# A change to a kernel

A Trainium2 kernel in Tile. Each change is traced through the code before it is run; then its result is given, and at the end why.

## The inputs

From the reference program:

~~~python
D_MODEL = 2048
BATCH = 1
SEQ = 256
DEPTH = 2
HEAD_DIM = 64
SGU_WIDTH = D_MODEL // 2
N_SGU_HEADS = SGU_WIDTH // HEAD_DIM
SGU_HEAD_DIM = SGU_WIDTH // N_SGU_HEADS
CHUNK = 128
ATTN_WIDTH = D_MODEL - SGU_WIDTH
N_Q_HEADS = ATTN_WIDTH // HEAD_DIM
N_KV_HEADS = 4
GROUP = N_Q_HEADS // N_KV_HEADS
WINDOW = 128
BLOCK = 128
NUM_BUCKETS = 32
MAX_DISTANCE = 128
IN_WIDTH = 2 * SGU_WIDTH + N_Q_HEADS * HEAD_DIM + 2 * N_KV_HEADS * HEAD_DIM
D_FF = -(-8 * D_MODEL // (3 * 256)) * 256
EPS = 1e-6
NEG_INF = -1e30
kernel_name = "hybrid_sgu_swa_sink_trunk"
_drawn_inputs = setup_inputs
def setup_inputs(seed: int = 0) -> dict:
    key = jax.random.key(seed)
    ks = jax.random.split(key, 20)
    f32 = jnp.float32
    nrm = lambda k, shape, sc: jax.random.normal(k, shape, f32) * sc
    gain = lambda k, shape: 1.0 + 0.02 * jax.random.normal(k, shape, f32)
    return {
        "x": jax.random.normal(ks[0], (BATCH, SEQ, D_MODEL), f32),
        "rel_bias": nrm(ks[1], (NUM_BUCKETS, N_Q_HEADS), 0.1),
        "norm1_g": gain(ks[2], (DEPTH, D_MODEL)),
        "w_in": nrm(ks[3], (DEPTH, D_MODEL, IN_WIDTH), D_MODEL ** -0.5),
        "sgu_norm_g": gain(ks[4], (DEPTH, N_SGU_HEADS, SGU_HEAD_DIM)),
        "sgu_w": nrm(ks[5], (DEPTH, N_SGU_HEADS, CHUNK, CHUNK), CHUNK ** -0.5),
        "sgu_b": gain(ks[6], (DEPTH, N_SGU_HEADS, CHUNK)),
        "q_norm_g": gain(ks[7], (DEPTH, HEAD_DIM)),
        "k_norm_g": gain(ks[8], (DEPTH, HEAD_DIM)),
        "sinks": nrm(ks[9], (DEPTH, N_Q_HEADS), 0.5),
        "out_norm_a": gain(ks[10], (DEPTH, SGU_WIDTH)),
        "out_norm_b": gain(ks[11], (DEPTH, ATTN_WIDTH)),
        "w_out": nrm(ks[12], (DEPTH, D_MODEL, D_MODEL), D_MODEL ** -0.5),
        "norm2_g": gain(ks[13], (DEPTH, D_MODEL)),
        "w_gate": nrm(ks[14], (DEPTH, D_MODEL, D_FF), D_MODEL ** -0.5),
        "w_up": nrm(ks[15], (DEPTH, D_MODEL, D_FF), D_MODEL ** -0.5),
        "w_down": nrm(ks[16], (DEPTH, D_FF, D_MODEL), D_FF ** -0.5),
    }
def setup_inputs(seed=0):
    import zlib
    import numpy as np
    out = dict(_drawn_inputs(seed))
    spreads = {}
    factors = {'sgu_norm_g': 7.437,
     'sgu_b': 4.959,
     'q_norm_g': 4.72,
     'k_norm_g': 4.646,
     'out_norm_a': 3.962,
     'out_norm_b': 3.755,
     'norm2_g': 3.852,
     'sinks': 5.55}
    for name, (base, spread) in spreads.items():
        noise = np.random.default_rng([zlib.crc32(name.encode()), seed]).standard_normal(out[name].shape)
        drawn = base * np.exp(spread * noise) if base else spread * noise
        out[name] = __import__('jax').numpy.asarray(drawn.astype(out[name].dtype))
    for name, factor in factors.items():
        out[name] = (out[name] * factor).astype(out[name].dtype)
    return out
~~~

## The kernel

This version passes the check below.

~~~python
import itertools
import math
from contextlib import ExitStack
import numpy as np
import concourse.bass as bass
import concourse.tile as tile
from concourse import mybir
from concourse.masks import make_identity
from concourse._compat import with_exitstack
F32 = mybir.dt.float32
F32R = mybir.dt.float32r
BF16 = mybir.dt.bfloat16
AF = mybir.ActivationFunctionType
ALU = mybir.AluOpType
AX = mybir.AxisListType
PSUM = bass.MemoryType.PSUM
DRAM = bass.MemoryType.DRAM
P = 128
D = 2048
SEQ = 256
NTOK = SEQ // P
L = 2
HD = 64
NH = 16
NKV = 4
GRP = NH // NKV
WIN = 128
NBUCKET = 32
MAXDIST = 128
SW = 1024
DFF = 5632
NB = 512
KT = D // P
EPS = 1e-6
NEG = -1e30
NI = 3584 // NB
NFF = DFF // NB
ND = D // NB
S_BLOCKS = (1, 2, 3, 4, 5, 6, 7, 8, 9, 10)
STD_ORDER = (
    ("gu", 0), ("down", (0, 1)), ("down", (2, 3)), ("down", (4, 5)), ("down", (6, 7)),
    ("down", (8, 9)), ("down", (10,)),
)
STD_SHARE = 0.61
RL = 512
WARM = 12
C_G1 = 0
C_G2 = C_G1 + KT
C_GA = C_G2 + KT
C_GB = C_GA + KT // 2
C_SB = C_GB + KT // 2
C_SK = C_SB + NH
C_QG = C_SK + NH
C_KG = C_QG + 1
C_L = C_KG + 1
@with_exitstack
def trunk(ctx, tc, x, xt, w_in, w_out, w_gate, w_up, w_down, sgu_w, sgu_g, consts,
          rel_bias, onehot, radd, out):
    nc = tc.nc
    cp = ctx.enter_context(tc.tile_pool(name="cp", bufs=1))
    wp = ctx.enter_context(tc.tile_pool(name="wp", bufs=1))
    tp = ctx.enter_context(tc.tile_pool(name="tp", bufs=8))
    zp = ctx.enter_context(tc.tile_pool(name="zp", bufs=9))
    ap = ctx.enter_context(tc.tile_pool(name="ap", bufs=2))
    sp = ctx.enter_context(tc.tile_pool(name="sp", bufs=4))
    dp = ctx.enter_context(tc.tile_pool(name="dp", bufs=1, space=DRAM))
    pa = ctx.enter_context(tc.tile_pool(name="pa", bufs=4, space=PSUM))
    pd = ctx.enter_context(tc.tile_pool(name="pd", bufs=2, space=PSUM))
    pm = ctx.enter_context(tc.tile_pool(name="pm", bufs=2, space=PSUM))
    def f(t):
        return t.bitcast(F32)
    def raw_load(src, parts=1):
        raw = wp.tile([P, 2, NB], F32, tag="raw", name="raw", bufs=6)
        n = 2 // parts
        for i in range(parts):
            nc.sync.dma_start(raw[:, i * n : (i + 1) * n, :], src[:, i * n : (i + 1) * n, :])
        return raw
    def split2(raw):
        wh = wp.tile([P, 2, NB], F32R, tag="wh", name="wh", bufs=4)
        wl = wp.tile([P, 2, NB], F32R, tag="wl", name="wl", bufs=4)
        step = 2 if clock[0] > 1 else 1
        for j in range(0, 2, step):
            src = raw[:, j : j + step, :]
            nc.scalar.copy(wh[:, j : j + step, :], src)
            nc.vector.tensor_tensor(
                wl[:, j : j + step, :], src, f(wh[:, j : j + step, :]), ALU.subtract
            )
        return wh, wl
    clock = [0]
    serial = itertools.count()
    pending = []
    def later(delay, fn):
        pending.append((clock[0] + delay, next(serial), fn))
    def tick(w=1.0):
        clock[0] += w
        due = sorted((e for e in pending if e[0] <= clock[0]), key=lambda e: e[:2])
        pending[:] = [e for e in pending if e[0] > clock[0]]
        for e in due:
            e[2]()
    def new_acc(pool=pa, tag="acc"):
        return [pool.tile([P, NB], F32, tag=tag, name=f"{tag}{t}") for t in range(NTOK)]
    turns = itertools.count()
    def small_ps(shape, name):
        pool, tag = ((pm, "sm"), (pd, "dacc"))[next(turns) % 2]
        return pool.tile(shape, F32, tag=tag, name=name)
    def mm3(acc, ah, al, wh, wl, first, last):
        nc.tensor.matmul(acc, ah, wh, start=first, stop=False)
        nc.tensor.matmul(acc, ah, wl, start=False, stop=False)
        nc.tensor.matmul(acc, al, wh, start=False, stop=last)
    def unit(src, acts, acc, first, last):
        raw = raw_load(src, 2 if clock[0] < 4 else 1)
        wh, wl = split2(raw)
        for j in range(2):
            act, aj = acts[j]
            for t in range(NTOK):
                ts = slice(t * P, (t + 1) * P)
                mm3(
                    acc[t], act[:, 0, aj, ts], act[:, 1, aj, ts], wh[:, j, :], wl[:, j, :],
                    first and j == 0, last and j == 1,
                )
        tick()
    def product(srcs, pairs):
        acc = new_acc()
        n = len(srcs)
        for i, src in enumerate(srcs):
            unit(src, [(pairs[i], 0), (pairs[i], 1)], acc, i == 0, i == n - 1)
        return acc
    cst = cp.tile([P, L, C_L], F32, tag="cst", name="cst")
    nc.sync.dma_start(cst, consts)
    junk = cp.tile([P, NB], BF16, tag="junk", name="junk")
    nc.vector.memset(junk, 1.0)
    heat = small_ps([P, NB], "heat")
    for i in range(WARM):
        nc.tensor.matmul(heat, junk[:, :P], junk, start=i == 0, stop=i == WARM - 1)
    mhalf = cp.tile([P, 16], F32, tag="mhalf", name="mhalf")
    nc.vector.memset(mhalf, -0.5)
    tab = cp.tile([P, 16], F32, tag="tab", name="tab")
    nc.scalar.copy(tab, mhalf)
    ident = cp.tile([P, P], F32, tag="ident", name="ident")
    make_identity(nc, ident)
    def small(shape, name):
        return sp.tile(shape, F32, tag=name, name=name)
    anchor = [None]
    def inv_rms(ss, n, width):
        ms = small([P, n], f"ms{n}")
        nc.vector.tensor_scalar(ms, ss, 1.0 / width, EPS, ALU.mult, ALU.add)
        r = small([P, n], f"ir{n}")
        anchor[0] = nc.gpsimd.tensor_tensor(r, ms, mhalf[:, :n], ALU.pow)
        return r
    def split_gain(ps, lay, col, tag):
        pair = tp.tile([P, 2, 2, SEQ], F32R, tag=tag, name=tag)
        for j in range(2):
            g = cst[:, lay, col + j : col + j + 1]
            nc.scalar.activation(pair[:, 0, j, :], ps[:, j, :], AF.Copy, scale=g)
            nc.vector.scalar_tensor_tensor(
                pair[:, 1, j, :], ps[:, j, :], g, f(pair[:, 0, j, :]), ALU.mult, ALU.subtract
            )
        return pair
    def transpose_pair(blocks, ps=None):
        ps = small_ps([P, 2, SEQ], "ps_t") if ps is None else ps
        for j in range(2):
            for t in range(NTOK):
                nc.tensor.transpose(
                    ps[:, j, t * P : (t + 1) * P], blocks[t][:, j * P : (j + 1) * P], ident
                )
        return ps
    def sum_sq(dst, src):
        nc.scalar.activation(junk[:, : src.free_size()], src, AF.Square, accum_out=dst)
    def finish_rms(ss, width):
        tot = small([P, 1], "tot")
        nc.vector.tensor_reduce(tot, ss, AX.X, ALU.add)
        return inv_rms(tot, 1, width)
    def head_inv(z, n):
        sq = zp.tile([P, NB], F32, tag="z", name="sq")
        nc.vector.tensor_tensor(sq[:, : n * HD], z, z, ALU.mult)
        ss = small([P, n], f"hs{n}")
        nc.vector.tensor_reduce(
            ss, sq[:, : n * HD].rearrange("p (h d) -> p h d", d=HD), AX.X, ALU.add
        )
        return inv_rms(ss, n, HD)
    def bc(a, n):
        return a.unsqueeze(2).to_broadcast([P, a.shape[1], n])
    xres = cp.tile([P, NTOK, D], F32, tag="xres", name="xres")
    rdram = dp.tile([NH, P, SEQ], F32, tag="rdram", name="rdram")
    pairs1 = []
    ss1 = [small([P, ND], "ss4") for t in range(NTOK)]
    def first_pair(p, pairs=pairs1):
        xr = zp.tile([P, 2, SEQ], F32, tag="z", name="xr")
        nc.sync.dma_start(xr, xt[:, 2 * p : 2 * p + 2, :])
        pairs.append(split_gain(xr, 0, C_G1 + 2 * p, "hT"))
    def load_x(t, h, ss=ss1):
        c = slice(h * D // 2, (h + 1) * D // 2)
        nc.sync.dma_start(xres[:, t, c], x[t * P : (t + 1) * P, c])
        for n in range(2 * h, 2 * h + 2):
            sum_sq(ss[t][:, n : n + 1], xres[:, t, n * NB : (n + 1) * NB])
    def rel_table():
        relb = cp.tile([NBUCKET, NH], F32, tag="relb", name="relb")
        nc.gpsimd.dma_start(relb, rel_bias)
        oneh = zp.tile([NBUCKET, RL], F32, tag="z", name="oneh")
        nc.gpsimd.dma_start(oneh, onehot)
        rad = zp.tile([NH, RL], F32, tag="z", name="rad")
        nc.gpsimd.dma_start(rad, radd)
        ps_r = small_ps([NH, RL], "ps_r")
        nc.tensor.matmul(ps_r, relb, oneh, start=True, stop=True)
        rsb = zp.tile([NH, RL], F32, tag="z", name="rsb")
        nc.vector.tensor_tensor(rsb, ps_r, rad, ALU.add)
        rline = dp.tile([NH, RL], F32, tag="rline", name="rline")
        nc.sync.dma_start(rline, rsb)
        skew = bass.AP(
            tensor=rline.tensor, offset=rline.offset + P - 1, ap=[[RL, NH], [-1, P], [1, SEQ]]
        )
        nc.sync.dma_start(rdram, skew)
    for p in range(2):
        first_pair(p)
    for p in range(2, KT // 2):
        later(p - 1, lambda p=p: first_pair(p))
    for i in range(2 * NTOK):
        later(5 + 2 * i, lambda i=i: load_x(i // 2, i % 2))
    later(11, rel_table)
    for lay in range(L):
        layer = {}
        def in_block(nb, lay=lay, pairs=pairs1):
            return product([w_in[lay, nb, c] for c in range(KT // 2)], pairs)
        def begin(lay=lay, layer=layer, ss1=ss1):
            layer["rstd1"] = [finish_rms(ss1[t], D) for t in range(NTOK)]
            nsink = small([P, NH], "nsink")
            nc.vector.tensor_scalar(nsink, cst[:, lay, C_SK : C_SK + NH], -1.0, None, ALU.mult)
            layer["nsink"] = nsink
        zkv = []
        kT = ap.tile([P, NKV, SEQ], F32, tag="big", name="kT", bufs=8)
        def kv_norm(acc, lay=lay, layer=layer, zkv=zkv, kT=kT):
            kd = []
            zz = ap.tile([P, NTOK, NB], F32, tag="big", name="zkv", bufs=8)
            for t in range(NTOK):
                z = zz[:, t]
                nc.scalar.activation(z, acc[t], AF.Copy, scale=layer["rstd1"][t])
                zkv.append(z)
                inv = head_inv(z[:, : NKV * HD], NKV)
                k2 = zp.tile([P, NKV, 2, HD], F32, tag="z", name="k2")
                kin = z[:, : NKV * HD].rearrange("p (h d) -> p h d", d=HD)
                for r in range(2):
                    nc.vector.tensor_tensor(k2[:, :, r, :], kin, bc(inv, HD), ALU.mult)
                kd.append(k2.rearrange("p h r d -> p (h r d)"))
            def to_T(c):
                ps = transpose_pair([kd[t][:, 2 * c * P : (2 * c + 2) * P] for t in range(NTOK)])
                nc.vector.tensor_scalar(
                    kT[:, 2 * c : 2 * c + 2, :], ps, cst[:, lay, C_KG : C_KG + 1], None, ALU.mult
                )
            for c in range(2):
                later(5 + c, lambda c=c: to_T(c))
        qT = [
            ap.tile([P, 4, SEQ], F32, tag="big", name=f"qT{b}", bufs=8) for b in range(2)
        ]
        def q_norm(b, acc, lay=lay, layer=layer, qT=qT):
            qn = []
            for t in range(NTOK):
                z = zp.tile([P, NB], F32, tag="z", name="zq")
                nc.scalar.activation(z, acc[t], AF.Copy, scale=layer["rstd1"][t])
                inv = head_inv(z, 8)
                z3 = z.rearrange("p (h d) -> p h d", d=HD)
                nc.vector.tensor_tensor(z3, z3, bc(inv, HD), ALU.mult)
                qn.append(z)
            def to_T(c):
                ps = transpose_pair([qn[t][:, 2 * c * P : (2 * c + 2) * P] for t in range(NTOK)])
                nc.vector.tensor_scalar(
                    qT[b][:, 2 * c : 2 * c + 2, :], ps, cst[:, lay, C_QG : C_QG + 1], None,
                    ALU.mult,
                )
            for c in range(2):
                later(5 + c, lambda c=c: to_T(c))
        ssb = [small([P, NKV], "ss4") for t in range(NTOK)]
        ob = {}
        bias = {}
        pairs_b = [None] * NKV
        def load_bias(g, bias=bias):
            bt = ap.tile([P, GRP, SEQ], F32, tag="big", name="bias", bufs=8)
            nc.gpsimd.dma_start(bt, rdram[g * GRP : (g + 1) * GRP].rearrange("h q k -> q h k"))
            bias[g] = bt
        def attend(g, t, par, zkv=zkv, kT=kT, qT=qT, ob=ob, bias=bias, layer=layer):
            nk = (t + 1) * P
            k0 = SEQ - nk
            nh = 2 * len(par)
            heads = [h for h in range(GRP) if h % 2 in par]
            step = heads[1] - heads[0]
            nkb = nk // P
            nsink = layer["nsink"]
            s = ap.tile([P, nh, nk], F32, tag="spt", name="s", bufs=4)
            for r in par:
                ps = small_ps([P, 2, nk], "ps_s")
                for i in range(2):
                    h = g * GRP + 2 * i + r
                    nc.tensor.matmul(
                        ps[:, i, :],
                        qT[h // 8][HD * r : HD * r + HD, (h % 8) // 2, t * P : (t + 1) * P],
                        kT[HD * r : HD * r + HD, g, :nk],
                        start=True,
                        stop=True,
                    )
                nc.vector.scalar_tensor_tensor(
                    s[:, par.index(r) :: len(par), :], ps, 1.0 / math.sqrt(HD),
                    bias[g][:, r::2, k0:], ALU.mult, ALU.add,
                )
            m = small([P, nh], f"m{nh}")
            nc.vector.tensor_reduce(m, s, AX.X, ALU.max)
            hs = slice(g * GRP + heads[0], (g + 1) * GRP, step)
            nm = small([P, nh], f"nm{nh}")
            nc.vector.scalar_tensor_tensor(nm, m, -1.0, nsink[:, hs], ALU.mult, ALU.min)
            es = small([P, nh], f"es{nh}")
            nc.vector.tensor_tensor(es, nm, nsink[:, hs], ALU.subtract)
            den = small([P, nh], f"den{nh}")
            for i in range(nh):
                nc.scalar.activation(
                    s[:, i, :], s[:, i, :], AF.Exp, bias=nm[:, i : i + 1],
                    accum_out=den[:, i : i + 1],
                )
            nc.scalar.activation(es, es, AF.Exp)
            rden = small([P, nh], f"rden{nh}")
            nc.vector.tensor_tensor(rden, den, es, ALU.add)
            nc.vector.reciprocal(rden, rden)
            pt = ap.tile([P, nh * nkb, P], F32, tag="spt", name="pt", bufs=4)
            def turn():
                pst = small_ps([P, nh * nkb, P], "ps_p")
                s4 = s.rearrange("p h (b k) -> p (h b) k", k=P)
                for i in range(nh * nkb):
                    nc.tensor.transpose(pst[:, i, :], s4[:, i, :], ident)
                nc.vector.tensor_copy(pt, pst)
            def weigh():
                pv = small_ps([P, nh, HD], "ps_v")
                for i in range(nh):
                    for b in range(nkb):
                        nc.tensor.matmul(
                            pv[:, i, :],
                            pt[:, i * nkb + b, :],
                            zkv[b][:, (NKV + g) * HD : (NKV + g + 1) * HD],
                            start=b == 0,
                            stop=b == nkb - 1,
                        )
                if (g, t) not in ob:
                    ob[g, t] = zp.tile([P, GRP * HD], F32, tag="z", name="ob")
                o3 = ob[g, t].rearrange("p (h d) -> p h d", d=HD)
                nc.vector.tensor_tensor(o3[:, heads[0] :: step, :], pv, bc(rden, HD), ALU.mult)
            later(3, turn)
            later(5, weigh)
        def attend_end(g, lay=lay, ob=ob, ssb=ssb, pairs_b=pairs_b):
            for t in range(NTOK):
                sum_sq(ssb[t][:, g : g + 1], ob[g, t])
            ps = transpose_pair([ob[g, t] for t in range(NTOK)])
            pairs_b[g] = split_gain(ps, lay, C_GB + 2 * g, "aT")
        gate = {}
        def v_gate(b, acc, lay=lay, layer=layer, gate=gate):
            wm = ap.tile([P, 8, P], F32, tag="big", name="wm", bufs=8)
            with tc.issue_after(layer["anchor"].ins):
                nc.gpsimd.dma_start(wm, sgu_w[lay, :, 8 * b : 8 * b + 8, :])
            nc.gpsimd.affine_select(
                out=wm, in_=wm, pattern=[[0, 8], [1, P]], compare_op=ALU.is_ge, fill=0.0,
                base=0, channel_multiplier=-1,
            )
            gb = zp.tile([P, NB], F32, tag="z", name="gb")
            nc.gpsimd.dma_start(gb, sgu_g[lay, b * NB : (b + 1) * NB].partition_broadcast(P))
            v = ap.tile([P, NTOK, NB], F32, tag="big", name="v", bufs=8)
            vh = v.rearrange("p c (h d) -> p h c d", d=HD)
            gate[b] = v
            def spatial(half):
                hs = slice(4 * half, 4 * half + 4)
                ps = small_ps([P, 4, NTOK, HD], "ps_g")
                for h in range(4):
                    nc.tensor.matmul(
                        ps[:, h], wm[:, 4 * half + h, :], vh[:, 4 * half + h],
                        start=True, stop=True,
                    )
                sb = cst[:, lay, C_SB + 8 * b + 4 * half : C_SB + 8 * b + 4 * half + 4]
                for t in range(NTOK):
                    nc.vector.tensor_tensor(vh[:, hs, t], ps[:, :, t], bc(sb, HD), ALU.add)
            for t in range(NTOK):
                nc.scalar.activation(v[:, t], acc[t], AF.Gelu, scale=layer["rstd1"][t])
                inv = head_inv(v[:, t], 8)
                v3 = v[:, t].rearrange("p (h d) -> p h d", d=HD)
                nc.vector.tensor_tensor(v3, v3, bc(inv, HD), ALU.mult)
                nc.vector.tensor_tensor(v[:, t], v[:, t], gb, ALU.mult)
            for half in range(2):
                later(6 + half, lambda half=half: spatial(half))
        ssa = [small([P, 2], "ss2") for t in range(NTOK)]
        pairs_a = []
        def u_gated(b, acc, lay=lay, layer=layer, gate=gate, ssa=ssa, pairs_a=pairs_a):
            us = []
            for t in range(NTOK):
                u = zp.tile([P, NB], F32, tag="z", name="u")
                nc.scalar.activation(u, acc[t], AF.Gelu, scale=layer["rstd1"][t])
                nc.vector.tensor_tensor(u, u, gate[b][:, t], ALU.mult)
                sum_sq(ssa[t][:, b : b + 1], u)
                us.append(u)
            def to_T(c):
                ps = transpose_pair([us[t][:, 2 * c * P : (2 * c + 2) * P] for t in range(NTOK)])
                pairs_a.append(split_gain(ps, lay, C_GA + 4 * b + 2 * c, "aT"))
            for c in range(2):
                later(2 + c, lambda c=c: to_T(c))
        def combine(ps, lay, col, ext):
            g = zp.tile([P, 2, SEQ], F32, tag="z", name="g")
            for j in range(2):
                nc.scalar.activation(
                    g[:, j, :], ps[:, j, :], AF.Copy, scale=cst[:, lay, col + j : col + j + 1]
                )
            pair = tp.tile([P, 2, 2, SEQ], F32R, tag="hT", name="hT")
            nc.scalar.copy(pair[:, 0], g)
            nc.vector.tensor_tensor(pair[:, 1], g, f(pair[:, 0]), ALU.subtract)
            q = g.rearrange("p j (t c) -> p (j t) c", t=NTOK)
            e = zp.tile([P, 4, P], F32, tag="z", name="e")
            nc.vector.tensor_tensor(
                e[:, 0:2, :], q[:, 0::3, :], q[:, 1:2, :].to_broadcast([P, 2, P]), ALU.subtract
            )
            nc.vector.scalar_tensor_tensor(
                e[:, 2, :], e[:, 0, :], -1.0, q[:, 3, :], ALU.mult, ALU.subtract
            )
            nc.vector.scalar_tensor_tensor(
                e[:, 3, :], e[:, 2, :], -1.0, q[:, 2, :], ALU.mult, ALU.subtract
            )
            x = ap.tile([P, 2, 4, P], F32R, tag="big", name="ext", bufs=8)
            nc.scalar.copy(x[:, 0], e)
            nc.vector.tensor_tensor(x[:, 1], e, f(x[:, 0]), ALU.subtract)
            ext.append(x)
            return pair
        def norm_block(n, ss, pairs, lay, col, ext=None):
            def to_T(c):
                lo = n * NB + 2 * c * P
                ps = pm.tile([P, 2, SEQ], F32, tag="sm", name="ps_n")
                transpose_pair([xres[:, t, lo : lo + 2 * P] for t in range(NTOK)], ps)
                at = col + 4 * n + 2 * c
                pairs.append(
                    split_gain(ps, lay, at, "hT") if ext is None else combine(ps, lay, at, ext)
                )
            for c in range(2):
                later(2 + c, lambda c=c: to_T(c))
            for t in range(NTOK):
                sum_sq(ss[t][:, n : n + 1], xres[:, t, n * NB : (n + 1) * NB])
        acc_kv = in_block(6)
        if lay == 0:
            later(5, begin)
            later(5, lambda: kv_norm(acc_kv))
        else:
            begin()
            kv_norm(acc_kv)
        acc = in_block(4)
        load_bias(0)
        q_norm(0, acc)
        units = [(g, t, par) for g in range(NKV) for t, par in ((0, (0, 1)), (1, (0,)), (1, (1,)))]
        for i, (g, t, par) in enumerate(units):
            at = 6 + (9 * i) // 4
            later(at, lambda g=g, t=t, par=par: attend(g, t, par))
            if i % 3 == 2:
                if g + 1 < NKV:
                    later(at, lambda g=g: load_bias(g + 1))
                later(at + 7, lambda g=g: attend_end(g))
        layer["anchor"] = anchor[0]
        q_norm(1, in_block(5))
        for b in range(2):
            v_gate(b, in_block(2 + b))
        for b in range(2):
            u_gated(b, in_block(b))
        rstd_b = [finish_rms(ssb[t], SW) for t in range(NTOK)]
        rstd_a = [finish_rms(ssa[t], SW) for t in range(NTOK)]
        ss2 = [small([P, ND], "ss4") for t in range(NTOK)]
        pairs2 = []
        ext2 = []
        def add_part(n, pairs, chunks, rstd):
            acc = product([w_out[lay, n, c] for c in chunks], pairs)
            for t in range(NTOK):
                xs = xres[:, t, n * NB : (n + 1) * NB]
                nc.vector.scalar_tensor_tensor(xs, acc[t], rstd[t], xs, ALU.mult, ALU.add)
        for part, n in (("b", 0), ("b", 1), ("a", 0), ("a", 1), ("b", 2), ("a", 2), ("b", 3), ("a", 3)):
            if part == "b":
                add_part(n, pairs_b, range(4, 8), rstd_b)
            else:
                add_part(n, pairs_a, range(4), rstd_a)
                norm_block(n, ss2, pairs2, lay, C_G2, ext2)
        rstd2 = [finish_rms(ss2[t], D) for t in range(NTOK)]
        nrstd2 = []
        for t in range(NTOK):
            nr = small([P, 1], "nr")
            nc.vector.tensor_scalar(nr, rstd2[t], -1.0, None, ALU.mult)
            nrstd2.append(nr)
        ss1 = [small([P, ND], "ss4") for t in range(NTOK)]
        pairs1 = []
        pairs_f = {}
        def act_T(b, c, sg, pairs_f=pairs_f):
            ps = pm.tile([P, 2, SEQ], F32, tag="sm", name="ps_f")
            transpose_pair([sg[t][:, 2 * c * P : (2 * c + 2) * P] for t in range(NTOK)], ps)
            pair = tp.tile([P, 2, 2, SEQ], F32R, tag="aT", name="aT")
            nc.scalar.copy(pair[:, 0], ps)
            nc.vector.tensor_tensor(pair[:, 1], ps, f(pair[:, 0]), ALU.subtract)
            pairs_f.setdefault(b, []).append(pair)
        def act_later(b, sg, act_T=act_T):
            for c in range(2):
                later(2 + c, lambda c=c: act_T(b, c, sg))
        def seven(b, lay=lay, pairs2=pairs2, ext2=ext2, act_later=act_later):
            bank = [pa.tile([P, NB], F32, tag="acc", name=f"m{i}") for i in range(4)]
            def s_unit(raw, m, i, op, first, last):
                wh, wl = split2(raw)
                for j in range(2):
                    ah, al = (op(2 * i + j, h) for h in range(2))
                    mm3(bank[m], ah, al, wh[:, j, :], wl[:, j, :], first and j == 0, last and j == 1)
                tick(0.5)
            def a_op(k, t):
                return lambda p, h: pairs2[p][:, h, k, t * P : (t + 1) * P]
            def e_op(n):
                return lambda p, h: ext2[p][:, h, n, :]
            kept = []
            for i in range(4):
                b12 = raw_load(w_up[lay, b, i, 0])
                b11 = raw_load(w_gate[lay, b, i, 0])
                b22 = raw_load(w_up[lay, b, i, 1])
                t1 = wp.tile([P, 2, NB], F32, tag="raw", name="t1", bufs=6)
                t2 = ap.tile([P, 2, NB], F32, tag="spt", name="t2", bufs=4)
                first, last = i == 0, i == 3
                s_unit(b11, 0, i, a_op(0, 0), first, last)
                yield 0.5
                nc.vector.tensor_tensor(t1, b11, b12, ALU.add)
                nc.vector.tensor_tensor(t2, t1, b22, ALU.add)
                nc.vector.tensor_tensor(b12, b12, b22, ALU.add)
                s_unit(t1, 1, i, e_op(1), first, last)
                yield 0.5
                s_unit(t2, 3, i, e_op(2), first, last)
                nc.gpsimd.dma_start(t2, w_gate[lay, b, i, 1], accum_op=ALU.add)
                yield 0.5
                s_unit(b12, 2, i, e_op(0), first, last)
                yield 0.5
                kept.append(t2)
            m1 = zp.tile([P, NB], F32, tag="z", name="m1")
            nc.scalar.copy(m1, bank[0])
            u1 = zp.tile([P, NB], F32, tag="z", name="u1")
            nc.vector.tensor_tensor(u1, bank[3], m1, ALU.add)
            c22 = zp.tile([P, NB], F32, tag="z", name="c22")
            c21 = zp.tile([P, NB], F32, tag="z", name="c21")
            nc.vector.tensor_tensor(c21, bank[2], u1, ALU.add)
            nc.vector.tensor_tensor(c22, bank[1], c21, ALU.add)
            nc.vector.tensor_tensor(u1, bank[1], u1, ALU.add)
            yield "turn"
            bank = [pa.tile([P, NB], F32, tag="acc", name=f"n{i}") for i in range(3)]
            for i in range(4):
                b21 = raw_load(w_gate[lay, b, i, 1])
                b22 = raw_load(w_up[lay, b, i, 1])
                first, last = i == 0, i == 3
                s_unit(b21, 0, i, a_op(1, 0), first, last)
                yield 0.5
                s_unit(kept[i], 1, i, a_op(1, 1), first, last)
                yield 0.5
                s_unit(b22, 2, i, e_op(3), first, last)
                yield 0.5
            sg = [m1, c21]
            for t, m in ((0, m1), (1, c21)):
                nc.vector.tensor_tensor(m, bank[t], m, ALU.add)
                nc.scalar.activation(m, m, AF.Silu, scale=rstd2[t])
            nc.vector.tensor_tensor(u1, bank[2], u1, ALU.add)
            for t, c in ((0, u1), (1, c22)):
                nc.vector.scalar_tensor_tensor(sg[t], c, nrstd2[t], sg[t], ALU.mult, ALU.mult)
            act_later(b, sg)
            yield "turn"
        seven_done = [False]
        def s_stream(seven=seven):
            for b in S_BLOCKS:
                yield from seven(b)
        def even(b, w, lay=lay, pairs2=pairs2):
            acc = new_acc(pd, "dacc")
            for i in range(4):
                for q in range(2):
                    acts = [(pairs2[2 * i + j], q) for j in range(2)]
                    unit(w[lay, b, i, q], acts, acc, i == 0 and q == 0, i == 3 and q == 1)
                    yield True
            return acc
        def gate_up(b, even=even, act_later=act_later):
            acc = yield from even(b, w_gate)
            sg = []
            for t in range(NTOK):
                s = zp.tile([P, NB], F32, tag="z", name="sg")
                nc.scalar.activation(s, acc[t], AF.Silu, scale=rstd2[t])
                sg.append(s)
            acc = yield from even(b, w_up)
            for t in range(NTOK):
                nc.vector.scalar_tensor_tensor(
                    sg[t], acc[t], rstd2[t], sg[t], ALU.mult, ALU.mult
                )
            act_later(b, sg)
        def down(blocks, final, lay=lay, pairs_f=pairs_f, norm_block=norm_block, ss1=ss1, pairs1=pairs1):
            for n in range(ND):
                while any(len(pairs_f.get(b, [])) < 2 for b in blocks):
                    yield False
                acc = new_acc() if seven_done[0] else new_acc(pd, "dacc")
                for k, b in enumerate(blocks):
                    for c in range(2):
                        pair = pairs_f[b][c]
                        unit(
                            w_down[lay, b, n, c], [(pair, 0), (pair, 1)], acc,
                            k == 0 and c == 0, k == len(blocks) - 1 and c == 1,
                        )
                        yield True
                for t in range(NTOK):
                    xs = xres[:, t, n * NB : (n + 1) * NB]
                    if final:
                        nc.vector.tensor_tensor(xs, acc[t], xs, ALU.add)
                    else:
                        o = zp.tile([P, NB], F32, tag="z", name="o")
                        nc.scalar.copy(o, acc[t])
                        nc.gpsimd.dma_start(xs, o, accum_op=ALU.add)
                    if final and lay == L - 1:
                        nc.sync.dma_start(out[t * P : (t + 1) * P, n * NB : (n + 1) * NB], xs)
                if final and lay < L - 1:
                    norm_block(n, ss1, pairs1, lay + 1, C_G1)
        def std_stream(gate_up=gate_up, down=down):
            for k, (kind, what) in enumerate(STD_ORDER):
                if kind == "gu":
                    yield from gate_up(what)
                else:
                    yield from down(what, k == len(STD_ORDER) - 1)
        other = std_stream()
        owed = 0.0
        for said in s_stream():
            turn = said == "turn"
            owed += 0.0 if turn else said * STD_SHARE
            for k in range(2):
                if (turn or (k == 0 and owed >= 1.0)) and next(other, False):
                    owed -= 1.0
        seven_done[0] = True
        for went in other:
            if not went:
                tick()
def _bucket(dist):
    n = np.maximum(dist, 0)
    exact = NBUCKET // 2
    nf = np.maximum(n, 1).astype(np.float32)
    large = exact + (
        np.log(nf / np.float32(exact)) / np.float32(math.log(MAXDIST / exact))
        * np.float32(NBUCKET - exact)
    ).astype(np.int32)
    return np.where(n < exact, n, np.minimum(large, NBUCKET - 1))
def _blocks(w):
    l, k, n = w.shape
    return np.ascontiguousarray(
        w.reshape(l, k // (2 * P), 2, P, n // NB, NB).transpose(0, 4, 1, 3, 2, 5)
    )
def _parities(w):
    l, k, n = w.shape
    return w.reshape(l, k // (4 * P), 2, 2, P, n // NB, NB).transpose(0, 5, 1, 3, 4, 2, 6)
def _cols(g):
    return g.reshape(-1, P).T
def kernel(**inputs):
    import concourse.bacc as bacc
    from concourse.bass_utils import run_bass_kernel_spmd
    a = {k: np.asarray(v) for k, v in inputs.items()}
    x = a["x"].reshape(SEQ, D)
    xt = x.T.reshape(KT, P, SEQ).transpose(1, 0, 2)
    consts = np.concatenate(
        [
            np.concatenate(
                [
                    _cols(a["norm1_g"][l]),
                    _cols(a["norm2_g"][l]),
                    _cols(a["out_norm_a"][l]),
                    _cols(a["out_norm_b"][l]),
                    a["sgu_b"][l].T,
                    np.broadcast_to(a["sinks"][l], (P, NH)),
                    np.concatenate([a["q_norm_g"][l]] * 2)[:, None],
                    np.concatenate([a["k_norm_g"][l]] * 2)[:, None],
                ],
                axis=1,
            )[:, None]
            for l in range(L)
        ],
        axis=1,
    )
    m = np.arange(RL)
    dist = 2 * P - 1 - m
    valid = (dist >= 0) & (dist < WIN)
    onehot = ((np.arange(NBUCKET)[:, None] == _bucket(dist)[None]) & valid[None]).astype(np.float32)
    radd = np.broadcast_to(np.where(valid, 0.0, NEG).astype(np.float32), (NH, RL))
    down = a["w_down"].reshape(L, NFF, 2, 2, P, ND, NB).transpose(0, 1, 5, 2, 4, 3, 6)
    arrays = {
        "x": x,
        "xt": xt,
        "w_in": _blocks(a["w_in"]),
        "w_out": _blocks(a["w_out"]),
        "w_gate": _parities(a["w_gate"]),
        "w_up": _parities(a["w_up"]),
        "w_down": down,
        "sgu_w": a["sgu_w"].transpose(0, 3, 1, 2),
        "sgu_g": a["sgu_norm_g"].reshape(L, SW),
        "consts": consts,
        "rel_bias": a["rel_bias"],
        "onehot": onehot,
        "radd": radd,
    }
    arrays = {f"in_{k}_dram": np.ascontiguousarray(v) for k, v in arrays.items()}
    nc = bacc.Bacc("TRN2", target_bir_lowering=False, num_devices=1)
    args = [
        nc.dram_tensor(k, v.shape, mybir.dt.from_np(v.dtype), kind="ExternalInput").ap()
        for k, v in arrays.items()
    ]
    args.append(nc.dram_tensor("out_0_dram", (SEQ, D), F32, kind="ExternalOutput").ap())
    with tile.TileContext(nc) as tc:
        trunk(tc, *args)
    r = run_bass_kernel_spmd(nc, [arrays], core_ids=[0])
    return r.results[0]["out_0_dram"].reshape(1, SEQ, D)
~~~

## The check

Each version is built for the chip and then run in the instruction-level simulator with its race detector on. The run must end, and the outputs must be finite and agree with the reference within bounds. A version can fail by a data race, a semaphore race, a deadlock, NaN or inf, wrong values, a read of memory that it has not written, or a refusal by the build. The simulator fills memory that was never written with NaN and refuses most reads of bytes that still belong to an earlier tile. Tile gives a tile its slot at its first write; tiles of one tag take their slots in the order in which the code first writes them, while other ready work may be reordered; a deadlock over slots is found when the kernel is built. The race detector takes semaphore waits and drains, with what follows from them, as order. Queue order serves between TensorE's matmuls and transposes, except in the row-tile case below; on another engine it does not order a compute instruction's write after an earlier compute instruction's read, whatever the distance. It also counts as data races, when nothing orders them, two engines on one PSUM bank and 32-partition quadrant, reads included; two matmuls from different row tiles of one tiling mode into one bank and quadrant; and two Pool instructions in which different Q7 cores both read or both write the same 16 partitions, the cores being counted from each operand's start partition. A wait on an engine's compute instruction covers its earlier compute instructions. Most reads of SBUF or PSUM bytes last written under another tensor's name are refused, padding included.

## Change 1, to the kernel above

~~~diff
--- before.py
+++ after.py
@@ -36,12 +36,14 @@
 NI = 3584 // NB
 NFF = DFF // NB
 ND = D // NB
-S_BLOCKS = (1, 2, 3, 4, 5, 6, 7, 8, 9, 10)
+S_BLOCKS = (2, 3, 4, 5, 6, 7, 8, 9, 10)
 STD_ORDER = (
-    ("gu", 0), ("down", (0, 1)), ("down", (2, 3)), ("down", (4, 5)), ("down", (6, 7)),
-    ("down", (8, 9)), ("down", (10,)),
+    ("gu", 0), ("down", (0, 2)), ("gu", 1), ("down", (1, 3)), ("down", (4, 5)),
+    ("down", (6, 7)), ("down", (8, 9)), ("down", (10,)),
 )
-STD_SHARE = 0.61
+SHARE_A = 0.44
+SHARE_B = 0.05
+TURN = 2
 RL = 512
 WARM = 12
 C_G1 = 0
@@ -59,8 +61,8 @@
     nc = tc.nc
     cp = ctx.enter_context(tc.tile_pool(name="cp", bufs=1))
     wp = ctx.enter_context(tc.tile_pool(name="wp", bufs=1))
-    tp = ctx.enter_context(tc.tile_pool(name="tp", bufs=8))
-    zp = ctx.enter_context(tc.tile_pool(name="zp", bufs=9))
+    tp = ctx.enter_context(tc.tile_pool(name="tp", bufs=6))
+    zp = ctx.enter_context(tc.tile_pool(name="zp", bufs=8))
     ap = ctx.enter_context(tc.tile_pool(name="ap", bufs=2))
     sp = ctx.enter_context(tc.tile_pool(name="sp", bufs=4))
     dp = ctx.enter_context(tc.tile_pool(name="dp", bufs=1, space=DRAM))
@@ -70,14 +72,14 @@
     def f(t):
         return t.bitcast(F32)
     def raw_load(src, parts=1):
-        raw = wp.tile([P, 2, NB], F32, tag="raw", name="raw", bufs=6)
+        raw = wp.tile([P, 2, NB], F32, tag="raw", name="raw", bufs=7)
         n = 2 // parts
         for i in range(parts):
             nc.sync.dma_start(raw[:, i * n : (i + 1) * n, :], src[:, i * n : (i + 1) * n, :])
         return raw
     def split2(raw):
-        wh = wp.tile([P, 2, NB], F32R, tag="wh", name="wh", bufs=4)
-        wl = wp.tile([P, 2, NB], F32R, tag="wl", name="wl", bufs=4)
+        wh = wp.tile([P, 2, NB], F32R, tag="wh", name="wh", bufs=5)
+        wl = wp.tile([P, 2, NB], F32R, tag="wl", name="wl", bufs=5)
         step = 2 if clock[0] > 1 else 1
         for j in range(0, 2, step):
             src = raw[:, j : j + step, :]
@@ -127,7 +129,7 @@
         return acc
     cst = cp.tile([P, L, C_L], F32, tag="cst", name="cst")
     nc.sync.dma_start(cst, consts)
-    junk = cp.tile([P, NB], BF16, tag="junk", name="junk")
+    junk = zp.tile([P, NB], BF16, tag="z", name="junk")
     nc.vector.memset(junk, 1.0)
     heat = small_ps([P, NB], "heat")
     for i in range(WARM):
@@ -148,7 +150,7 @@
         anchor[0] = nc.gpsimd.tensor_tensor(r, ms, mhalf[:, :n], ALU.pow)
         return r
     def split_gain(ps, lay, col, tag):
-        pair = tp.tile([P, 2, 2, SEQ], F32R, tag=tag, name=tag)
+        pair = tp.tile([P, 2, 2, SEQ], F32R, tag=tag, name=tag, bufs={"hT": 8, "aT": 6}[tag])
         for j in range(2):
             g = cst[:, lay, col + j : col + j + 1]
             nc.scalar.activation(pair[:, 0, j, :], ps[:, j, :], AF.Copy, scale=g)
@@ -165,7 +167,8 @@
                 )
         return ps
     def sum_sq(dst, src):
-        nc.scalar.activation(junk[:, : src.free_size()], src, AF.Square, accum_out=dst)
+        void = zp.tile([P, NB], BF16, tag="z", name="void")
+        nc.scalar.activation(void[:, : src.free_size()], src, AF.Square, accum_out=dst)
     def finish_rms(ss, width):
         tot = small([P, 1], "tot")
         nc.vector.tensor_reduce(tot, ss, AX.X, ALU.add)
@@ -300,21 +303,21 @@
                     s[:, par.index(r) :: len(par), :], ps, 1.0 / math.sqrt(HD),
                     bias[g][:, r::2, k0:], ALU.mult, ALU.add,
                 )
-            m = small([P, nh], f"m{nh}")
+            m = small([P, GRP], "m")[:, :nh]
             nc.vector.tensor_reduce(m, s, AX.X, ALU.max)
             hs = slice(g * GRP + heads[0], (g + 1) * GRP, step)
-            nm = small([P, nh], f"nm{nh}")
+            nm = small([P, GRP], "nm")[:, :nh]
             nc.vector.scalar_tensor_tensor(nm, m, -1.0, nsink[:, hs], ALU.mult, ALU.min)
-            es = small([P, nh], f"es{nh}")
+            es = small([P, GRP], "es")[:, :nh]
             nc.vector.tensor_tensor(es, nm, nsink[:, hs], ALU.subtract)
-            den = small([P, nh], f"den{nh}")
+            den = small([P, GRP], "den")[:, :nh]
             for i in range(nh):
                 nc.scalar.activation(
                     s[:, i, :], s[:, i, :], AF.Exp, bias=nm[:, i : i + 1],
                     accum_out=den[:, i : i + 1],
                 )
             nc.scalar.activation(es, es, AF.Exp)
-            rden = small([P, nh], f"rden{nh}")
+            rden = small([P, GRP], "rden")[:, :nh]
             nc.vector.tensor_tensor(rden, den, es, ALU.add)
             nc.vector.reciprocal(rden, rden)
             pt = ap.tile([P, nh * nkb, P], F32, tag="spt", name="pt", bufs=4)
@@ -391,7 +394,9 @@
                 us.append(u)
             def to_T(c):
                 ps = transpose_pair([us[t][:, 2 * c * P : (2 * c + 2) * P] for t in range(NTOK)])
-                pairs_a.append(split_gain(ps, lay, C_GA + 4 * b + 2 * c, "aT"))
+                pairs_a.append(
+                    split_gain(ps, lay, C_GA + 4 * b + 2 * c, "aT" if b == 0 else "hT")
+                )
             for c in range(2):
                 later(2 + c, lambda c=c: to_T(c))
         def combine(ps, lay, col, ext):
@@ -400,7 +405,7 @@
                 nc.scalar.activation(
                     g[:, j, :], ps[:, j, :], AF.Copy, scale=cst[:, lay, col + j : col + j + 1]
                 )
-            pair = tp.tile([P, 2, 2, SEQ], F32R, tag="hT", name="hT")
+            pair = tp.tile([P, 2, 2, SEQ], F32R, tag="hT", name="hT", bufs=8)
             nc.scalar.copy(pair[:, 0], g)
             nc.vector.tensor_tensor(pair[:, 1], g, f(pair[:, 0]), ALU.subtract)
             q = g.rearrange("p j (t c) -> p (j t) c", t=NTOK)
@@ -504,25 +509,32 @@
             def e_op(n):
                 return lambda p, h: ext2[p][:, h, n, :]
             kept = []
-            for i in range(4):
+            ready = {}
+            def sums(i):
+                b11 = raw_load(w_gate[lay, b, i, 0])
                 b12 = raw_load(w_up[lay, b, i, 0])
-                b11 = raw_load(w_gate[lay, b, i, 0])
                 b22 = raw_load(w_up[lay, b, i, 1])
-                t1 = wp.tile([P, 2, NB], F32, tag="raw", name="t1", bufs=6)
+                t1 = wp.tile([P, 2, NB], F32, tag="raw", name="t1", bufs=7)
                 t2 = ap.tile([P, 2, NB], F32, tag="spt", name="t2", bufs=4)
-                first, last = i == 0, i == 3
-                s_unit(b11, 0, i, a_op(0, 0), first, last)
-                yield 0.5
                 nc.vector.tensor_tensor(t1, b11, b12, ALU.add)
                 nc.vector.tensor_tensor(t2, t1, b22, ALU.add)
                 nc.vector.tensor_tensor(b12, b12, b22, ALU.add)
+                ready[i] = b11, t1, t2, b12
+            sums(0)
+            for i in range(4):
+                first, last = i == 0, i == 3
+                b11, t1, t2, t3 = ready.pop(i)
+                s_unit(b11, 0, i, a_op(0, 0), first, last)
+                yield SHARE_A
                 s_unit(t1, 1, i, e_op(1), first, last)
-                yield 0.5
+                yield SHARE_A
+                if not last:
+                    sums(i + 1)
                 s_unit(t2, 3, i, e_op(2), first, last)
                 nc.gpsimd.dma_start(t2, w_gate[lay, b, i, 1], accum_op=ALU.add)
-                yield 0.5
-                s_unit(b12, 2, i, e_op(0), first, last)
-                yield 0.5
+                yield SHARE_A
+                s_unit(t3, 2, i, e_op(0), first, last)
+                yield SHARE_A
                 kept.append(t2)
             m1 = zp.tile([P, NB], F32, tag="z", name="m1")
             nc.scalar.copy(m1, bank[0])
@@ -540,11 +552,11 @@
                 b22 = raw_load(w_up[lay, b, i, 1])
                 first, last = i == 0, i == 3
                 s_unit(b21, 0, i, a_op(1, 0), first, last)
-                yield 0.5
+                yield SHARE_B
                 s_unit(kept[i], 1, i, a_op(1, 1), first, last)
-                yield 0.5
+                yield SHARE_B
                 s_unit(b22, 2, i, e_op(3), first, last)
-                yield 0.5
+                yield SHARE_B
             sg = [m1, c21]
             for t, m in ((0, m1), (1, c21)):
                 nc.vector.tensor_tensor(m, bank[t], m, ALU.add)
@@ -614,8 +626,8 @@
         owed = 0.0
         for said in s_stream():
             turn = said == "turn"
-            owed += 0.0 if turn else said * STD_SHARE
-            for k in range(2):
+            owed += TURN if turn else said
+            for k in range(TURN):
                 if (turn or (k == 0 and owed >= 1.0)) and next(other, False):
                     owed -= 1.0
         seven_done[0] = True
~~~

### Trace

1. The hunks, in order.
 - Constants: `S_BLOCKS` loses 1. `STD_ORDER` gets `("gu", 1)` between `("down", (0, 2))` and `("down", (1, 3))`. The pacing becomes `SHARE_A` 0.44, `SHARE_B` 0.05, `TURN` 2.
 - Pools: `tp` 8 to 6 and `zp` 9 to 8; tag `raw` 6 to 7; `wh` and `wl` 4 to 5.
 - `junk` moves from `cp` into `zp` tag `z`. `sum_sq` writes a fresh `void` in tag `z`.
 - `split_gain` and `combine` name `bufs`: `hT` 8, `aT` 6. `act_T` names none, so its `aT` takes the `tp` default of 6.
 - Attention statistics: `[P, GRP]` tiles sliced to `[:, :nh]`.
 - `u_gated`: pairs of b == 1 take tag `hT`.
 - `seven`: loads and sums are moved into `sums(i)`, one trip ahead.
 - Main loop: `owed` accounting with `TURN`.

2. Space. Slot sizes: `raw`, `wh`, `wl` 4096 bytes times 7+5+5 = 69632; `tp` 4096 times 14 = 57344; `z` 2048 times 8 = 16384; `big` 4096 times 8 = 32768; `spt` 4096 times 4 = 16384; `xres` 16384. The sum is 208896. The rest of `cp`: `cst` 656 (672 padded), `mhalf` 64, `tab` 64, `ident` 512, `relb` 64, in all 1376, giving 210272. `sp` has 18 tags times 4 slots; 17 of 32 bytes and `nsink` of 64 make 2432, giving 212704. The Trainium skill's SBUF page gives about 208 KiB usable, which is 212992. The sum is narrowly under it, so no refusal follows.

3. Statistics slices. Does `nm[:, i : i + 1]` read an unwritten column? `m`, `nm`, `es`, `den` and `rden` are each used only through `[:, :nh]`, and `den` is filled column by column for i below `nh`. All columns read are written under that name.

4. `junk` and `void`. `nc.vector.memset(junk, 1.0)` precedes the warm-up matmuls, which are its only readers now. `void` is written as a scrap output and never read; it holds one `z` slot for one instruction. It is BF16 `[P, NB]` and the largest source is 512 wide. No stale read.

5. `hT` in phase w_out. `pairs1` uses 8 slots until `in_block(1)`. The two `hT` pairs of `pairs_a` come after, at 2 and 3 ticks into `add_part`. Then `pairs2` writes 0 to 5 by the time of `("b", 3)`, making 8 live. Pairs 6 and 7 are made by `norm_block(3, ...)`, after `("a", 3)` has read the last of `pairs_a`. Every slot comes free from work already written; closed.

6. `aT` before w_out. After `in_block(4)`, `attend_end` falls at ticks 17, 24, 31 and 37, and `u_gated(0)` comes after 32 ticks with `to_T` at 34 and 35. That is 4 + 2 = 6 live tiles for 6 slots, exactly full. `add_part` reads them without needing a further `aT`. Closed.

7. `sums(i + 1)`. `b11`, `t1` and `b12` (as `t3`) are held over from one trip to the next, in `raw`. At `sums(i + 1)` the older `b11` and `t1` have been read by their `s_unit`; `t3` is still to be read. So old `t3`, new `b11`, `b12`, `b22` and `t1` make 5 of 7, and the new sums can proceed without the standard stream. `t2` uses `spt`, 4 slots for 4 kept tiles. At the next block's `sums(0)`, `t2` waits for `kept[0]`, whose last reader `s_unit(kept[i], 1, ...)` is already written. The order of sums is `t1` from `b11` and `b12`, `t2` from `t1` and `b22`, then `b12` overwritten: right.

8. `aT` in the feed-forward part. Each finished block takes 2 slots, so 6 slots hold three blocks. Which order do blocks reach `act_T`, and which does `down` release? A `gu` is 8 + 8 = 16 units; a `down` of two blocks is 4 × 2 × 2 = 16 units. So the standard stream runs `gu 0` in units 1-16, `down (0, 2)` in 17-32, `gu 1` in 33-48, `down (1, 3)` in 49-64.

9. Pacing. One `seven` adds 16 × 0.44 = 7.04, a turn of 2, 12 × 0.05 = 0.6, and a turn of 2: 11.64. A successful `next` subtracts 1. Outside turns it needs `owed >= 1.0`; in a turn 2 is added and at most 2 are taken. `owed` never goes below 0, so units done never exceed the total added.

10. First trip: `seven(2)` registers `act_later` after 9.64 is added, so block 2 comes first. `gu 0` ends at unit 16, in `seven(3)` or later, so block 0 is next. Block 3 is registered at the end of `seven(3)`, at most 21 units. Live: 2, 0, 3, which is 6 slots. `down (0, 2)` has both its blocks and needs no further `aT`, so it can release 2 and 0.

11. Middle trip: block 4 is registered near the end of `seven(4)`, with at most 11.64 × 2 + 9.64 = 32.92 added. It takes slots that `down (0, 2)` frees. Block 5 is registered near the end of `seven(5)`, with 11.64 × 3 + 9.64 = 44.56 added, so at most 44 units are done. `gu 1` needs unit 48 and one further `next` before `act_later(1)` is called.

12. Could block 1 still be written earlier than block 5? `act_later` sets delays of 2 and 3 ticks, and each standard unit does `tick()` of 1. From unit 44 to unit 48 there are four ticks at least, so both `act_T` calls of block 5 have fired before block 1 is registered. The `aT` order is 2, 0, 3, 4, 5, 1.

13. Slots at block 1's first `aT` write. Released: 2 and 0, by `down (0, 2)`. Held: 3, 4, 5, two tiles each, all 6. Block 3 is released by `down (1, 3)`, whose every `n` reads `pairs_f[1]` as well as `pairs_f[3]`. Blocks 4 and 5 are released by `down (4, 5)`, which is after that and accumulates into `xres`. Could it run first by reordering? Its code is only written once `down (1, 3)` has finished, its `w_down` tiles come after in `raw`, `wh` and `wl` order, and those slots are held by the units of `down (1, 3)`, which wait for block 1. So `nc.scalar.copy(pair[:, 0], ps)` of block 1 waits on a slot whose holders wait on it. This is a cycle of slots, met in layer 0.

14. `zp` at 8: `seven` holds `m1`, `u1`, `c21`, `c22`, and `gate_up` holds two `sg`; `o`, `void`, `g` and `e` are short-lived. This is tight but does not change step 13.

15. Weighing. The data paths of the new sums, slices and tags close, and space fits narrowly. The `aT` cycle does not depend on engine timing, because the writing order is fixed by the Python pacing. It is a slot deadlock, which is found when the kernel is built, so it precedes any value or race. The forecast is a deadlock.

Verdict before the run: it deadlocks (chance of passing: 4 in 100).

### Result

The version deadlocked.

~~~text
DeadlockException: Deadlock detected!
Tile aT_5391 (needed by I-5392, InstTensorCopy from kernel.py::493) is waiting for a slot of tag 'aT' (without tag= or offset=, a tile's tag is its name) of pool 'tp' (bufs=6); all of that tag's slots are held by aT_3988, aT_4031, aT_4593, aT_4644, aT_5198, aT_5241.
Tile wh_5586 (needed by I-5588, InstTensorCopy from kernel.py::86) is waiting for a slot of tag 'wh' (without tag= or offset=, a tile's tag is its name) of pool 'wp' (bufs=5); all of that tag's slots are held by wh_5438, wh_5466, wh_5494, wh_5523, wh_5559.
Tile raw_5693 (needed by I-5694, InstDMACopy from kernel.py::78) is waiting for a slot of tag 'raw' (without tag= or offset=, a tile's tag is its name) of pool 'wp' (bufs=7); all of that tag's slots are held by raw_5584, raw_5602, raw_5623, raw_5625, raw_5657, raw_5659, raw_5691.
If the tiles on a line above must be live at the same time, raise bufs= for their tag or give some of them another tag.
  line 709, in kernel: with tile.TileContext(nc) as tc:
~~~

## Trying a fix

Step 13 found it: `aT_5391` is block 1's first pair, and the six `aT` holders, `aT_3988` to `aT_5241`, are blocks 3, 4 and 5. The full `wh` and `raw` lines are consequences. With `aT` kept at 6 slots and blocks 3, 4 and 5 written before block 1, `STD_ORDER` must release two of those blocks before block 1.

~~~diff
--- before.py
+++ after.py
@@ -39,5 +39,5 @@
 S_BLOCKS = (2, 3, 4, 5, 6, 7, 8, 9, 10)
 STD_ORDER = (
-    ("gu", 0), ("down", (0, 2)), ("gu", 1), ("down", (1, 3)), ("down", (4, 5)),
+    ("gu", 0), ("down", (0, 2)), ("down", (3, 4)), ("gu", 1), ("down", (1, 5)),
     ("down", (6, 7)), ("down", (8, 9)), ("down", (10,)),
 )
~~~

`down (3, 4)` now takes units 33-48 and `gu 1` 49-64, so block 1 finds only 5 and 6 held and fits. Block 7, registered with 67.84 added, waits until `down (1, 5)` ends at unit 80; meanwhile its two `sm` tiles stay held, but the standard stream uses `dacc`. Each block is still summed once. The tight `z` slots and races in layer 1, which the deadlock hid, remain the risk; a pass is likely. Chance of passing: 82 in 100.

The patched version passed the check.

The run confirms that the reordered `STD_ORDER` breaks the cycle and that the check finds no other fault behind it; the patched version was not run on a chip. The patch cures the fault and gives up the early place of `gu 1`.

One claim needs its reason and one is off. "must release two of those blocks": block 1 itself takes only two slots, but with `down (3,)` in place of `down (3, 4)`, `act_later(1)` would come at the 57th `next`, after `act_later(6)` at 56.2 added, and block 6 would compete for those two slots. "until `down (1, 5)` ends at unit 80": block 1's pairs are last read in units 77 and 78.

## Why change 1 failed

The deciding rule is Tile's: tiles of a tag are first written in code order, and a slot comes free only after its tile's last use. Each feed-forward block keeps two `aT` tiles until its `down`.

The original kernel was protected by 8 slots and by one order: `s_stream` made blocks 1 to 10 in rising order, and the `down` calls released them in that order.

On a chip. The build stops while the instructions are being ordered, so no program exists and nothing reaches a chip.

The trace in hindsight. Step 13 decided it, standing on the unit counts of steps 8 to 12, and the run bore it out.

Step 10 gave only upper bounds for "block 0 is next"; recounting, the 17th `next` falls at the thirteenth yield of `seven(3)`, before block 3, so the order holds. Step 13 is too broad on the `raw` slots: counting the tiles in writing order, units 49 to 53 of `down (1, 3)` hold the five `wh` slots, but only `raw_5584` and `raw_5602` belong to that `down`. The other five `raw` tiles are `b21` and `b22` loads of `seven(6)`, which wait behind unit 54 for `wh` slots. The cycle is unchanged.

The narrow fit of step 2 is settled: the patched version has the same total and builds. Step 14's `zp` at 8 also stands in the patched version.

To carry over. When a change moves a producer, reorders the consumers or lowers `bufs` of a shared tag, write out the order in which tiles of the shared tag are first written and the order in which their consumers release them; count how many are live when the late producer needs its slot, and compare with `bufs`, including calls that take the pool's default. A full tag alone is only a wait, as for block 7 in the patched version; it is a deadlock when the release of the needed slot waits, directly or through other slots, for the very tile that needs it.
